# A change to a kernel

A Trainium2 kernel in Tile for eight cores. Each change is traced through the code before it is run; then its result is given, and at the end why.

## The inputs

From the reference program:

~~~python
D_MODEL = 1024
BATCH = 1
SEQ = 512
DEPTH = 1
MLA_HEADS = 8
MLA_Q_RANK = 384
MLA_KV_RANK = 256
MLA_NOPE = 64
MLA_ROPE = 32
MLA_V = 64
ROPE_BASE = 10000.0
DIFF_HEADS = 4
DIFF_D = 64
IN_SPLITS = (MLA_Q_RANK, MLA_KV_RANK, MLA_ROPE,
             2 * DIFF_HEADS * DIFF_D, 2 * DIFF_HEADS * DIFF_D, DIFF_HEADS * 2 * DIFF_D)
IN_WIDTH = sum(IN_SPLITS)
IN_OFFSETS = tuple(int(v) for v in np.cumsum(IN_SPLITS)[:-1])
REL_BUCKETS = 32
REL_MAX_DIST = 128
MEM_LEN = 256
MEM_HEADS = 4
MEM_HEAD_DIM = D_MODEL // MEM_HEADS
D_FF = 2816
Q_BLOCK = 128
ALPHA = (2.0 * DEPTH) ** 0.25
BETA = (8.0 * DEPTH) ** -0.25
LN_EPS = 1e-5
RMS_EPS = 1e-6
kernel_name = "hybrid_mla_diffattn_macaron_deepnorm"
~~~

The reference program's inputs, by name, type and shape, before any split over the cores:

~~~text
x: bfloat16 [1, 512, 1024]
mem: bfloat16 [1, 256, 1024]
rel_bias: bfloat16 [32, 8]
ffn1_w1: bfloat16 [1, 1024, 2816]
ffn1_w3: bfloat16 [1, 1024, 2816]
ffn1_w2: bfloat16 [1, 2816, 1024]
ln1_g: bfloat16 [1, 1024]
ln1_b: bfloat16 [1, 1024]
w_in: bfloat16 [1, 1024, 2208]
q_norm_g: bfloat16 [1, 384]
kv_norm_g: bfloat16 [1, 256]
w_q_b: bfloat16 [1, 384, 768]
w_kv_b: bfloat16 [1, 256, 1024]
lam_q1: bfloat16 [1, 64]
lam_k1: bfloat16 [1, 64]
lam_q2: bfloat16 [1, 64]
lam_k2: bfloat16 [1, 64]
diff_norm_g: bfloat16 [1, 128]
w_gate: bfloat16 [1, 1024, 2048]
b_gate: bfloat16 [1, 2048]
w_up_mla: bfloat16 [1, 512, 1024]
w_up_diff: bfloat16 [1, 512, 1024]
w_o: bfloat16 [1, 1024, 1024]
ln2_g: bfloat16 [1, 1024]
ln2_b: bfloat16 [1, 1024]
mem_w_q: bfloat16 [1, 1024, 1024]
mem_w_kv: bfloat16 [1, 1024, 2048]
mem_w_o: bfloat16 [1, 1024, 1024]
ln3_g: bfloat16 [1, 1024]
ln3_b: bfloat16 [1, 1024]
ffn2_w1: bfloat16 [1, 1024, 2816]
ffn2_w3: bfloat16 [1, 1024, 2816]
ffn2_w2: bfloat16 [1, 2816, 1024]
ln4_g: bfloat16 [1, 1024]
ln4_b: bfloat16 [1, 1024]
~~~

## The kernel

This version passes the check below.

~~~python
import math
import numpy as np
import concourse.bass as bass
from concourse import mybir
BF = mybir.dt.bfloat16
F16 = mybir.dt.float16
F32 = mybir.dt.float32
ALU = mybir.AluOpType
ACTF = mybir.ActivationFunctionType
AX = mybir.AxisListType
GROUPS = [list(range(8))]
SHARD = ("core_a", "core_b", "hbm")
ALPHA = 2.0 ** 0.25
NEG = -1e30
def input_shard_spec():
    return {
        "rel_bias": (None, SHARD),
        "ffn1_w1": (None, None, SHARD),
        "ffn1_w3": (None, None, SHARD),
        "ffn1_w2": (None, SHARD, None),
        "ffn2_w1": (None, None, SHARD),
        "ffn2_w3": (None, None, SHARD),
        "ffn2_w2": (None, SHARD, None),
        "w_gate": (None, None, SHARD),
        "b_gate": (None, SHARD),
        "w_q_b": (None, None, SHARD),
        "w_kv_b": (None, None, SHARD),
    }
def _bucket(n):
    n = np.maximum(n, 0)
    nf = np.maximum(n, 1).astype(np.float32)
    large = 16 + (np.log(nf / np.float32(16)) / np.float32(math.log(128 / 16)) * np.float32(16)).astype(np.int32)
    large = np.minimum(large, 31)
    return np.where(n < 16, n, large)
def _tables():
    p = np.arange(128)
    ident = np.eye(128, dtype=np.float32)
    same = (p[:, None] % 64 == p[None, :] % 64).astype(np.float32)
    avg = 0.5 * same
    dif = avg * np.where(p[:, None] < 64, 1.0, -1.0)
    anti = ident[::-1].copy()
    mask = np.where(p[:, None] >= p[None, :], 0.0, NEG)
    squares = np.concatenate([ident, avg, dif, anti, mask], axis=1).astype(np.float32)
    inv = 10000.0 ** (-np.arange(0, 32, 2, dtype=np.float32) / np.float32(32))
    ang = np.arange(512, dtype=np.float32)[:, None] * inv[None, :].astype(np.float32)
    cos, sin = np.cos(ang).astype(np.float32), np.sin(ang).astype(np.float32)
    sc = np.float32(96 ** -0.5)
    ropeq = np.concatenate([cos.T, cos.T, -sin.T, sin.T], axis=0) * sc
    ropek = np.concatenate([cos, cos, -sin, sin], axis=1)
    n = np.arange(640) * -1 + 511
    onehot = np.zeros((33, 640), np.float32)
    ok = n >= 0
    onehot[_bucket(n)[ok], np.nonzero(ok)[0]] = 1.0
    onehot[32, ~ok] = 1.0
    par = np.zeros((8, 128, 2), np.float32)
    for r in range(8):
        par[r, :, r % 2] = 0.5
    f = np.float32
    return squares.astype(f), ropeq.astype(f), ropek.astype(f), onehot.astype(f), par.astype(f)
def kernel(tc, ins, outs):
    nc = tc.nc
    out = outs[0]
    pe, dve, act, pool_e, sp = nc.tensor, nc.vector, nc.scalar, nc.gpsimd, nc.sync
    squares, ropeq, ropek, onehot, par = _tables()
    c_sq = nc.inline_tensor(squares, name="c_squares")
    c_rq = nc.inline_tensor(ropeq, name="c_ropeq")
    c_rk = nc.inline_tensor(ropek, name="c_ropek")
    c_oh = nc.inline_tensor(onehot, name="c_onehot")
    c_par = nc.inline_tensor(par, name="c_par")
    pid = sp.partition_id()
    def gate(dmas, after):
        for d in dmas:
            tc.add_manual_dep(d.ins, after.ins.name,
                              mybir.DependencyInfo(mybir.DependencyClass.Sync, mybir.DependencyReason.DATA), reason="prefetch window")
    with (
        tc.sbuf_pool(name="sb", bufs=1) as sb,
        tc.psum_pool(name="ps", bufs=1) as ps,
        tc.tile_pool(name="dr", bufs=1, space=bass.MemoryType.DRAM) as dr,
        tc.manual_schedule(),
    ):
        def st(name, shape, dt, tag=None):
            return sb.tile(shape, dt, name=name, tag=tag or name)
        def pt(name, shape, bank, dt=F32):
            return ps.tile(shape, dt, name=name, tag=f"bank{bank}")
        def kk(j):
            return j // 2 + 4 * (j % 2)
        warm = st("warm", [128, 512], BF)
        dve.memset(warm[:], 0.0)
        xs = st("xs", [128, 4, 1024], BF, tag="big_a")
        x_v = ins["x"][0].rearrange("(t p) d -> p t d", p=128)
        sqf = st("sqf", [128, 384], F32)
        def ffn_tiles(pfx):
            w13 = st(pfx + "_w13", [128, 8, 2, 352], BF, tag="w13")
            w2 = st(pfx + "_w2", [128, 3, 1024], BF, tag="w2")
            vs = [ins[f"{pfx}_w{i}"][0].rearrange("(k p) f -> p k f", p=128) for i in (1, 3)]
            return w13, w2, vs, ins[pfx + "_w2"][0]
        w13a, w2a, vs, v2 = ffn_tiles("ffn1")
        sp.dma_start(out=xs[:, :, 0:256], in_=x_v[:, :, 0:256])
        act.dma_start(out=sqf[:, 0:128], in_=c_sq[:, 0:128])
        for c in range(4):
            k0 = 2 * c
            sp.dma_start(out=w13a[:, k0:k0 + 2, 0, :], in_=vs[0][:, k0:k0 + 2, :])
            act.dma_start(out=w13a[:, k0:k0 + 2, 1, :], in_=vs[1][:, k0:k0 + 2, :])
            if c < 3:
                sp.dma_start(out=xs[:, :, 256 * c + 256:256 * c + 512], in_=x_v[:, :, 256 * c + 256:256 * c + 512])
        sp.dma_start(out=w2a[:, 0:2, :], in_=v2[0:256, :].rearrange("(k p) d -> p k d", p=128))
        sp.dma_start(out=w2a[0:96, 2, :], in_=v2[256:352, :])
        ohb = st("ohb", [33, 640], BF, tag="th0")
        pool_e.dma_start(out=ohb[:], in_=c_oh[:, :])
        relb = st("relb", [33, 1], BF)
        pool_e.memset(relb[:], NEG)
        pool_e.dma_start(out=relb[0:32, :], in_=ins["rel_bias"][:, :])
        pool_e.dma_start(out=sqf[:, 128:384], in_=c_sq[:, 128:384])
        jmb = st("jmb", [128, 256], BF)
        pool_e.dma_start(out=jmb[:], in_=c_sq[:, 384:640])
        gvec = st("gvec", [56, 128], BF)
        row = 0
        grow = {}
        for nm in ("ln1_g", "ln1_b", "ln2_g", "ln2_b", "ln3_g", "ln3_b", "q_norm_g", "kv_norm_g", "diff_norm_g", "b_gate"):
            n = ins[nm].shape[1] // 128
            pool_e.dma_start(out=gvec[row:row + n, :], in_=ins[nm][0].rearrange("(k p) -> k p", p=128))
            grow[nm] = row
            row += n
        lamv = st("lamv", [128, 4, 64], BF)
        for i, nm in enumerate(("lam_q1", "lam_k1", "lam_q2", "lam_k2")):
            pool_e.dma_start(out=lamv[:, i, :], in_=ins[nm][0:1, :].broadcast_to([128, 64]))
        mems = st("mems", [128, 2, 1024], BF, tag="wA")
        sp.dma_start(out=mems[:], in_=ins["mem"][0].rearrange("(t p) d -> p t d", p=128))
        wmk = st("wmk", [128, 8, 128], BF, tag="r1")
        wmv = st("wmv", [128, 8, 128], BF, tag="r2")
        wmkv_v = ins["mem_w_kv"][0].rearrange("(k p) f -> p k f", p=128)
        sp.dma_start(out=wmk[:], in_=wmkv_v[:, :, bass.ds(pid * 128, 128)])
        sp.dma_start(out=wmv[:], in_=wmkv_v[:, :, bass.ds(pid * 128 + 1024, 128)])
        gsb = st("gsb", [1, 640], BF, tag="th1")
        gdr = dr.tile([1, 640], BF, name="gdr")
        hank = st("hank", [128, 512], BF)
        g0 = gdr[:]
        def bias_table():
            for i in range(2):
                gps = pt(f"gps{i}", [1, 320], 6 + i)
                pe.matmul(gps[:], lhsT=relb[:], rhs=ohb[:, i * 320:(i + 1) * 320], start=True, stop=True)
                dve.tensor_copy(gsb[:, i * 320:(i + 1) * 320], gps[:])
            sp.dma_start(out=gdr[:], in_=gsb[:])
            base_loads()
        xown = st("xown", [128, 512], BF)
        x_rows = ins["x"][0, bass.ds(pid * 64, 64), :]
        winc = st("winc", [128, 8, 672], BF)
        win_v = ins["w_in"][0].rearrange("(k p) f -> p k f", p=128)
        wqk = st("wqk", [128, 8, 128], BF)
        wvd = st("wvd", [128, 8, 128], BF)
        wqb = st("wqb", [128, 3, 96], BF)
        wkvb = st("wkvb", [128, 2, 128], BF)
        rqt = st("rqt", [128, 512], F32)
        rkt = st("rkt", [128, 64], F32)
        part = st("part", [128, 2], F32)
        def base_loads():
            sp.dma_start(out=xown[0:64, :], in_=x_rows[:, 0:512])
            sp.dma_start(out=xown[64:128, :], in_=x_rows[:, 512:1024])
            for k0 in range(0, 8, 2):
                sp.dma_start(out=winc[:, k0:k0 + 2, :], in_=win_v[:, k0:k0 + 2, 0:672])
            sp.dma_start(out=hank[:], in_=bass.AP(tensor=g0.tensor, offset=g0.offset, ap=[[1, 128], [1, 512]]))
            sp.dma_start(out=rkt[64:128, :], in_=c_rk[bass.ds(pid * 64, 64), :])
            sp.dma_start(out=part[:], in_=c_par[bass.ds(pid, 1), :, :].rearrange("o p t -> (o p) t"))
            sp.dma_start(out=wqk[:, :, 0:64], in_=win_v[:, :, bass.ds(pid * 64 + 672, 64)])
            sp.dma_start(out=wqk[:, :, 64:128], in_=win_v[:, :, bass.ds(pid * 64 + 1184, 64)])
        paced = []
        def bulk(out_ap, in_ap, after=None, pace=True):
            d = sp.dma_start(out=out_ap, in_=in_ap)
            if pace and len(paced) >= 3:
                gate([d], paced[-3])
            if after is not None:
                gate([d], after)
            paced.append(d)
        idb = st("idb", [128, 128], BF)
        dve.tensor_copy(idb[:], sqf[:, 0:128])
        idh = st("idh", [128, 128], F16)
        dve.tensor_copy(idh[:], sqf[:, 0:128])
        a_hi = float(np.float16(ALPHA))
        a_lo = float(np.float16(ALPHA - a_hi))
        alh = st("alh", [128, 2, 128], F16)
        dve.tensor_scalar(out=alh[:, 0, :], in0=sqf[:, 0:128], scalar1=a_hi, scalar2=None, op0=ALU.mult)
        dve.tensor_scalar(out=alh[:, 1, :], in0=sqf[:, 0:128], scalar1=a_lo, scalar2=None, op0=ALU.mult)
        avg = sqf[:, 128:256]
        dif = sqf[:, 256:384]
        wps = pt("wps", [128, 512], 0)
        for i in range(5):
            pe.matmul(wps[:], lhsT=warm[:, 0:128], rhs=warm[:], start=True, stop=True)
        onesd = st("onesd", [128, 128], BF)
        pool_e.memset(onesd[:], 1.0 / 128)
        onesh = st("onesh", [128, 128], F16)
        pool_e.memset(onesh[:], 1.0)
        dq = st("dq", [128, 512], F16)
        dk = st("dk", [128, 512], F16)
        pool_e.memset(dq[64:128, :], 0.0)
        pool_e.memset(dk[64:128, :], 0.0)
        xT = st("xT", [128, 8, 512], BF, tag="big_b")
        def x_chunk(k):
            tp = pt(f"xtp{k}", [128, 4, 128], 6 + k % 2, BF)
            for t in range(4):
                pe.transpose(tp[:, t, :], xs[:, t, k * 128:(k + 1) * 128], idb[:])
            src = tp[:].rearrange("p t c -> p (t c)")
            if k % 2 == 0:
                dve.tensor_copy(xT[:, k, :], src)
            else:
                act.copy(xT[:, k, :], src)
        LANDED = ((0, 0, 256), (1, 0, 128), (1, 128, 256))
        HB = ((4, 1), (0, 4), (5, 3))
        PIECES = ((0, 256), (256, 128), (384, 128))
        def receivers(nm):
            return [st(f"{nm}rcv{q}", [128, 8, w], BF, tag=f"rcv{q}") for q, (_, w) in enumerate(PIECES)]
        MS = ((0, 128), (128, 128), (256, 96))
        def ffn(rhs, w13, w2, nm, cc, sems, rcv, before=None):
            hp = [[pt(f"{nm}h{m}{i}", [128, 512], 2 * m + i) for i in range(2)] for m in range(3)]
            for ks in (range(0, 4), range(4, 8)):
                order = [(k, m) for k in ks for m in range(3)] if ks[0] == 0 else [(k, m) for m in range(3) for k in ks]
                for k, m in order:
                    if before is not None:
                        before(k, m)
                    o, n = MS[m]
                    j = k if nm == "f1" else (4, 0, 1, 2, 3, 5, 6, 7)[k]
                    for i in range(2):
                        pe.matmul(hp[m][i][0:n, :], lhsT=w13[:, k if nm == "f1" else kk(j), i, o:o + n], rhs=rhs(j),
                                  start=k == 0, stop=k == 7)
            aT = st(nm + "aT", [128, 3, 512], BF, tag="aT")
            sl = st(nm + "sl", [128, 3, 512], BF, tag="sl")
            for m in range(3):
                n = MS[m][1]
                act.activation(sl[0:n, m, :], hp[m][0][0:n, :], ACTF.Silu)
                dve.tensor_tensor(out=aT[0:n, m, :], in0=hp[m][1][0:n, :], in1=sl[0:n, m, :], op=ALU.mult)
            outs_ = []
            for q, (c0, w) in enumerate(PIECES):
                snd = st(f"{nm}snd{q}", [128, 8, w], BF, tag=f"snd{q}")
                per = min(512 // w, 4)
                for g in range(0, 8 // per, 2):
                    ops = [pt(f"{nm}o{q}{g + e}", [128, per, w], (6, 7, 0, 1)[g + e] if q == 0 else ((2, 3), (6, 7))[q - 1][e]) for e in range(2)]
                    for ms in ((0, 1), (2,)):
                        for e, op in enumerate(ops):
                            for s in range(per):
                                t0 = (per * (g + e) + s) * 64
                                for m in ms:
                                    n = MS[m][1]
                                    for h in range(2):
                                        pe.matmul(op[h * 64:(h + 1) * 64, s, :], lhsT=aT[0:n, m, t0:t0 + 64],
                                                  rhs=w2[0:n, m, h * 512 + c0:h * 512 + c0 + w],
                                                  start=m == 0 and s == 0, stop=m == 2, skip_group_check=True)
                    for e, op in enumerate(ops):
                        dst = snd[:, per * (g + e):per * (g + e + 1), :]
                        if e == 0:
                            act.activation(dst, op[:], ACTF.Copy, scale=0.5)
                        else:
                            evac = dve.tensor_scalar(out=dst, in0=op[:], scalar1=0.5, scalar2=None, op0=ALU.mult)
                inc = cc.remote_dma_broadcast_einops(rcv[q][:], snd[:], remote_sem=sems[q], rearrange="R p S f -> S p R f")
                cc.wait_inc(sems[q], inc, acquire=[rcv[q][:]])
            return evac
        half = st("halfc", [128, 1], F32)
        pool_e.memset(half[:], -0.5)
        epsv = st("epsv", [128, 3], F32)
        pool_e.memset(epsv[:, 0:1], 0.0)
        pool_e.memset(epsv[:, 1:2], 1e-5)
        pool_e.memset(epsv[:, 2:3], 1e-6)
        warm_count = [0]
        def keep_warm(n):
            if n:
                wps = pt(f"wps{warm_count[0]}", [128, 512], 0)
                warm_count[0] += 1
                for _ in range(n):
                    pe.matmul(wps[:], lhsT=idb[:], rhs=warm[:], start=True, stop=True)
        def norm(ys, nm, fill=(lambda: None, lambda: None), cols=((0, 0, 256), (1, 0, 256))):
            n = len(cols)
            bs = st(f"{nm}bs", [128, n, 6], F32, tag=f"bs{n}")
            sp_ = pt(nm + "sps", [128, 2], 6)
            pe.matmul(sp_[:], lhsT=avg, rhs=epsv[:, 0:2], start=True, stop=False, skip_group_check=True)
            for i, (q, c0, c1) in enumerate(cols):
                dve.bn_stats(out=bs[:, i, :], in_=ys[q][:, c0:c1])
            mv = st(nm + "mv", [128, 2], F32, tag="mv")
            dve.bn_aggr(out=mv[:], in_=bs[:].rearrange("p a b -> p (a b)"))
            fill[0]()
            pe.matmul(sp_[:], lhsT=avg, rhs=mv[:], start=False, stop=True, skip_group_check=True)
            mp_ = pt(nm + "mps", [128, 1], 3)
            pe.matmul(mp_[:], lhsT=avg, rhs=mv[:, 0:1], start=True, stop=True)
            mean = mp_
            fill[1]()
            d2 = st(nm + "d2", [128, 1], F32, tag="d2")
            act.activation(d2[:], sp_[:, 0:1], ACTF.Square, bias=mv[:, 0:1], scale=-1.0)
            std = st(nm + "std", [128, 1], F32, tag="std")
            act.activation(std[:], sp_[:, 1:2], ACTF.Sqrt, bias=d2[:], scale=1.0)
            rstd = st(nm + "rstd", [128, 1], F32, tag="rstd")
            def finish():
                dve.reciprocal(out=rstd[:], in_=std[:])
            return mean, rstd, finish
        def table(func):
            wsil = st(f"tab{len(tabs)}", [128, 1], F32, tag="tab")
            tabs.append(0)
            act.activation(wsil[:], ones1[:], func)
        tabs = []
        ones1 = st("ones1", [128, 1], F32)
        pool_e.memset(ones1[:], 1.0)
        def ln_T(ys, nm, gi, bi, fill=None, **kw):
            mean, rstd, finish = norm(ys, nm, fill or (lambda: None, lambda: keep_warm(5)), **kw)
            finish()
            nmr = st(nm + "nmr", [128, 1], F32, tag="nmr")
            dve.scalar_tensor_tensor(out=nmr[:], in0=mean[:], scalar=-1.0, in1=rstd[:], op0=ALU.mult, op1=ALU.mult)
            xh = st(nm + "xh", [128, 512], F16, tag="xh")
            dve.tensor_scalar(out=xh[:, 0:256], in0=ys[0], scalar1=mean[:], scalar2=rstd[:], op0=ALU.subtract, op1=ALU.mult)
            act.activation(xh[:, 256:512], ys[1], ACTF.Identity, bias=nmr[:], scale=rstd[:])
            tps = [pt(nm + f"tp{i}", [128, n], bank, F16) for i, (n, bank) in enumerate(((256, 7), (128, 6), (64, 3), (64, 2)))]
            hT = st(nm + "hT", [128, 8, 64], F16)
            for b in range(3):
                pe.transpose(tps[b // 2][:, (b % 2) * 128:(b % 2) * 128 + 128], xh[:, b * 128:(b + 1) * 128], idh[:])
            for h in range(2):
                r = slice(h * 64, h * 64 + 64)
                pe.transpose(tps[2 + h][:], xh[r, 384:512], idh[r, r])
            gains = [gT[:, o:o + 8].rearrange("p (h b) -> p b h", h=2)[:, 0:2, :].rearrange("p b (h o) -> p b h o", o=1).broadcast_to([128, 2, 2, 64]) for o in (gi, bi)]
            hm = st(nm + "hm", [128, 2, 2, 64], F32, tag="hm")
            dve.tensor_tensor(out=hm[:], in0=tps[0][:].rearrange("p (b h t) -> p b h t", b=2, h=2), in1=gains[0], op=ALU.mult)
            dve.tensor_tensor(out=hT[:, 0:4, :].rearrange("p (b h) t -> p b h t", h=2), in0=hm[:], in1=gains[1], op=ALU.add)
            for j in (4, 7, 5, 6):
                k = kk(j)
                src, g, o = tps[(1, 1, 2, 3)[j - 4]][:, (j == 5) * 64:(j == 5) * 64 + 64], gT[:, gi + k:gi + k + 1], gT[:, bi + k:bi + k + 1]
                if j == 7:
                    dve.tensor_scalar(out=hT[:, j, :], in0=src, scalar1=g, scalar2=o, op0=ALU.mult, op1=ALU.add)
                else:
                    op = act.activation(hT[:, j, :], src, ACTF.Identity, bias=o, scale=g)
            hT_ops.append(op)
            if nm != "l1":
                keep_warm(3)
            return hT
        hT_ops = []
        def residual(yt, hT, start=True):
            for q in range(2):
                for b in (2 * q, 2 * q + 1):
                    for a in range(2):
                        for h in range(2):
                            pe.matmul(yt[q][h * 64:(h + 1) * 64, (b % 2) * 128:(b % 2) * 128 + 128],
                                      lhsT=hT[:, 2 * b + h, :], rhs=alh[:, a, :],
                                      start=start and b % 2 == 0 and a == 0, stop=False, skip_group_check=True)
        def reduce8(yt, rcv, pieces=range(len(PIECES)), start=False):
            for q in pieces:
                c0, w = PIECES[q]
                for r in range(8):
                    pe.matmul(yt[c0 // 256][:, c0 % 256:c0 % 256 + w], lhsT=idb[:], rhs=rcv[q][:, r, :], start=start and r == 0 and c0 % 256 == 0, stop=r == 7, skip_group_check=True)
        gT = st("gT", [128, 56], F32)
        bgh = st("bgh", [128, 2], F32)
        dgs = st("dgs", [128, 1], F32)
        lt = st("lt", [128, 2, 64], F32)
        ls = st("ls", [128, 2], F32)
        def side():
            gtp = pt("gtp", [128, 56], 7, BF)
            pe.transpose(gtp[:], gvec[:], idb[0:56, 0:56])
            dve.tensor_copy(gT[:], gtp[:])
            dve.tensor_scalar(out=dgs[:], in0=gT[:, grow["diff_norm_g"]:grow["diff_norm_g"] + 1], scalar1=0.4, scalar2=None, op0=ALU.mult)
            dve.tensor_scalar(out=bgh[:], in0=gT[:, 54:56], scalar1=0.5, scalar2=None, op0=ALU.mult)
            dve.tensor_tensor(out=lt[:, 0, :], in0=lamv[:, 0, :], in1=lamv[:, 1, :], op=ALU.mult)
            dve.tensor_tensor(out=lt[:, 1, :], in0=lamv[:, 2, :], in1=lamv[:, 3, :], op=ALU.mult)
            dve.tensor_reduce(out=ls[:], in_=lt[:], op=ALU.add, axis=AX.X)
        def x_ahead(k, m):
            if (k, m) == (3, 2):
                bias_table()
            if (k, m) == (4, 2):
                side()
            if m != 0:
                return
            for c in ((0, 1) if k == 0 else (k + 1, k + 2) if k in (1, 3, 5) else ()):
                x_chunk(c)
        rcv1 = receivers("f1")
        kvA = st("kvA", [128, 8, 512], F16, tag="big_a")
        hAt = st("hA", [128, 2, 8, 4, 64], F16, tag="wB")
        hA = [hAt[:, i] for i in range(2)]
        cA = st("cA", [128, 8, 6, 64], F16)
        def hAj(j):
            return hA[j // 4][:, :, j % 4, :]
        def send_h(cc, dst, hT, sems):
            for i, (j0, d) in enumerate(dst):
                n = d.shape[2]
                inc = cc.remote_dma_broadcast_einops(d.rearrange("p r j t -> p r (j t)"),
                                                     hT[:, j0:j0 + n, :].rearrange("p j t -> p (j t)"),
                                                     remote_sem=sems[i], repeat="R p f -> S p R f")
                cc.wait_inc(sems[i], inc, acquire=[d])
        with tc.collective(replica_groups=GROUPS, shared_outs=[r[:] for r in rcv1] + [hAt[:], cA[:], kvA[:]], sems=7) as cc:
            p_sent = ffn(lambda k: xT[:, k, :], w13a, w2a, "f1", cc, cc.sems[0:3], rcv1, before=x_ahead)
            jb = jmb[:, 0:128]
            mkb = jmb[:, 128:256]
            y1 = [pt(f"y1{q}", [128, 256], 4 + q)[:] for q in range(2)]
            for q in range(2):
                for a in range(2):
                    pe.matmul(y1[q], lhsT=alh[:, a, :], rhs=xown[:, q * 256:(q + 1) * 256], start=a == 0, stop=False, skip_group_check=True)
            mT = st("mT", [128, 8, 256], BF, tag="wg0")
            def mem_turn(bank, t, k0, n):
                tp = pt(f"mtp{bank}", [128, n, 128], bank, BF)
                for k in range(n):
                    pe.transpose(tp[:, k, :], mems[:, t, (k0 + k) * 128:(k0 + k + 1) * 128], idb[:])
                return mT[:, k0:k0 + n, t * 128:(t + 1) * 128], tp[:]
            mkv = st("mkv", [128, 512], F16)
            le = st("le", [128, 2], F32)
            table(ACTF.Sqrt)
            gate([sp.dma_start(out=wvd[:], in_=win_v[:, :, bass.ds((pid // 2) * 128 + 1696, 128)])], p_sent)
            gate([sp.dma_start(out=wqb[:], in_=ins["w_q_b"][0].rearrange("(k p) f -> p k f", p=128))], p_sent)
            gate([sp.dma_start(out=wkvb[:], in_=ins["w_kv_b"][0].rearrange("(k p) f -> p k f", p=128))], p_sent)
            gate([sp.dma_start(out=rqt[64:128, :], in_=c_rq[:, :])], p_sent)
            wgs = st("wgs", [128, 8, 256], BF)
            gate([sp.dma_start(out=wgs[:], in_=ins["w_gate"][0].rearrange("(k p) f -> p k f", p=128))], p_sent)
            wu = st("wu", [128, 8, 1024], BF, tag="wA")
            wu_v = [ins[nm][0].rearrange("(k p) f -> p k f", p=128) for nm in ("w_up_mla", "w_up_diff")]
            for k in range(2):
                bulk(wu[:, k, :], wu_v[0][:, k, :], p_sent, False)
            sq_v = {nm: ins[nm][0].rearrange("(k p) f -> p k f", p=128) for nm in ("w_o", "mem_w_q", "mem_w_o")}
            reduce8(y1, rcv1)
            late = [mem_turn(1, 1, 0, 4), mem_turn(0, 0, 0, 8)]
            def mem_evac():
                act.copy(*late[0])
                dve.tensor_copy(*late[1])
            def mem_rest():
                dve.tensor_copy(*mem_turn(2, 1, 4, 4))
                mem_ps.append(mem_values())
                mem_keys(range(4))
            def mem_values():
                mvp = pt("mvp", [128, 2, 128], 1)
                for t in range(2):
                    for k in range(8):
                        pe.matmul(mvp[:, t, :], lhsT=mT[:, k, t * 128:(t + 1) * 128], rhs=wmv[:, k, :], start=k == 0, stop=k == 7)
                return mvp
            mkp_ = []
            def mem_keys(ks):
                if not mkp_:
                    mkp_.append(pt("mkp", [128, 256], 0))
                mkp = mkp_[0]
                for k in ks:
                    pe.matmul(mkp[:], lhsT=wmk[:, k, :], rhs=mT[:, k, :], start=k == 0, stop=k == 7)
            mem_ps = []
            h1T = ln_T(y1, "l1", grow["ln1_g"], grow["ln1_b"], (mem_evac, mem_rest), cols=LANDED)
            mem_keys(range(4, 8))
            act.copy(mkv[:, 256:512], mem_ps[0][:].rearrange("p a b -> p (a b)"))
            act.copy(mkv[:, 0:256], mkp_[0][:])
            send_h(cc, ((0, hA[0]), (4, hA[1])), h1T, cc.sems[3:5])
            bulk(wu[:, 2, :], wu_v[0][:, 2, :], hT_ops[-1], False)
            cpa = pt("cpa", [128, 384], 2)
            cpb = pt("cpb", [128, 384], 3)
            for j in range(8):
                pe.matmul(cpa[0:64, 0:384], lhsT=h1T[:, j, :], rhs=winc[:, kk(j), 0:384], start=j == 0, stop=j == 7)
                pe.matmul(cpb[64:128, 0:288], lhsT=h1T[:, j, :], rhs=winc[:, kk(j), 384:672], start=j == 0, stop=j == 7)
            wq = st("wq", [128, 3, 128], F16)
            wk = st("wk", [128, 2, 128], F16)
            for b in range(3):
                g = gT[:, grow["q_norm_g"] + b:grow["q_norm_g"] + b + 1]
                dve.tensor_scalar(out=wq[:, b, 0:96], in0=wqb[:, b, :], scalar1=g, scalar2=None, op0=ALU.mult)
                dve.tensor_scalar(out=wq[:, b, 96:112], in0=wqb[:, b, 80:96], scalar1=g, scalar2=None, op0=ALU.mult)
                dve.tensor_scalar(out=wq[:, b, 112:128], in0=wqb[:, b, 64:80], scalar1=g, scalar2=None, op0=ALU.mult)
            for b in range(2):
                g = gT[:, grow["kv_norm_g"] + b:grow["kv_norm_g"] + b + 1]
                dve.tensor_scalar(out=wk[:, b, :], in0=wkvb[:, b, :], scalar1=g, scalar2=None, op0=ALU.mult)
            wkm = st("wkm", [128, 2, 128], F16)
            for b in range(2):
                for i in range(2):
                    dve.tensor_scalar(out=wkm[:, b, i * 64:i * 64 + 64], in0=wk[:, b, 64:128], scalar1=part[:, i:i + 1], scalar2=None, op0=ALU.mult)
            scr = st("scr", [128, 384], BF)
            ss = st("ss", [128, 1], F32)
            act.activation(scr[64:128, 0:256], cpb[64:128, 0:256], ACTF.Square, scale=256 ** -0.5, accum_out=ss[64:128, :])
            act.activation(scr[0:64, :], cpa[0:64, :], ACTF.Square, scale=384 ** -0.5, accum_out=ss[0:64, :])
            cstd = st("cstd", [128, 1], F32)
            act.activation(cstd[:], ss[:], ACTF.Sqrt, bias=epsv[:, 2:3], scale=1.0)
            cn = st("cn", [128, 384], F16)
            dve.memset(cn[64:128, 256:320], 0.0)
            kr1 = st("kr1", [128, 32], F32)
            kr2 = st("kr2", [128, 32], F32)
            dve.tensor_tensor(out=kr1[64:128, :], in0=cpb[64:128, 256:288], in1=rkt[64:128, 0:32], op=ALU.mult)
            dve.tensor_tensor(out=kr2[64:128, 0:16], in0=cpb[64:128, 272:288], in1=rkt[64:128, 32:48], op=ALU.mult)
            dve.tensor_tensor(out=kr2[64:128, 16:32], in0=cpb[64:128, 256:272], in1=rkt[64:128, 48:64], op=ALU.mult)
            for i in range(2):
                pool_e.tensor_tensor(out=cn[64:128, 320 + 32 * i:352 + 32 * i], in0=kr1[64:128, :], in1=kr2[64:128, :], op=ALU.add)
            rc = st("rc", [128, 1], F32)
            dve.reciprocal(out=rc[:], in_=cstd[:])
            dve.tensor_scalar(out=cn[0:64, 0:384], in0=cpa[0:64, 0:384], scalar1=rc[0:64, :], scalar2=None, op0=ALU.mult)
            act.activation(cn[64:128, 0:256], cpb[64:128, 0:256], ACTF.Copy, scale=rc[64:128, :])
            act.activation(le[:], ls[:], ACTF.Exp)
            keep_warm(2)
            qps = pt("qps", [128, 512], 6)
            kps = pt("kps", [128, 512], 7)
            def diff_qk(js):
                for j in js:
                    pe.matmul(qps[0:64, :], lhsT=wqk[:, kk(j), 0:64], rhs=hAj(j), start=j == 0, stop=j == 7)
                    pe.matmul(kps[64:128, :], lhsT=wqk[:, kk(j), 64:128], rhs=hAj(j), start=j == 0, stop=j == 7)
            diff_qk(range(0, 5))
            ctp = pt("ctp", [128, 3, 128], 1, F16)
            for b in range(3):
                pe.transpose(ctp[:, b, :], cn[:, b * 128:(b + 1) * 128], idh[:])
            cT = st("cT", [128, 384], F16)
            c_sent = dve.tensor_copy(cT[:], ctp[:].rearrange("p a b -> p (a b)"))
            inc = cc.remote_dma_broadcast_einops(cA[:].rearrange("p r j t -> p r (j t)"), cT[:],
                                                 remote_sem=cc.sems[5], repeat="R p f -> S p R f")
            cc.wait_inc(cc.sems[5], inc, acquire=[cA[:]])
            inc = cc.remote_dma_broadcast_einops(kvA[:], mkv[:], remote_sem=cc.sems[6], repeat="R p f -> S p R f")
            cc.wait_inc(cc.sems[6], inc, acquire=[kvA[:]])
        nlam = st("nlam", [128, 1], F32)
        dve.scalar_tensor_tensor(out=nlam[:], in0=le[:, 1:2], scalar=-0.2, in1=le[:, 0:1], op0=ALU.add, op1=ALU.subtract)
        g4 = st("g4", [128, 2, 512], BF)
        for k in range(3, 8):
            bulk(wu[:, k, :], wu_v[k // 4][:, k % 4, :], c_sent)
        wo = st("wo", [128, 8, 1024], BF, tag="wg0")
        for k in range(6):
            bulk(wo[:, k, :], sq_v["w_o"][:, k, :])
        wmq = st("wmq", [128, 8, 1024], BF, tag="wg1")
        w13b, w2b, vs, v2 = ffn_tiles("ffn2")
        g_sent_ = []
        def load_ffn2():
            for i in range(2):
                for k0 in range(0, 8, 2):
                    bulk(w13b[:, k0:k0 + 2, i, :], vs[i][:, k0:k0 + 2, :], g_sent_[0], False)
            bulk(w2b[:, 0:2, :], v2[0:256, :].rearrange("(k p) d -> p k d", p=128), g_sent_[0], False)
            bulk(w2b[0:96, 2, :], v2[256:352, :], g_sent_[0], False)
        S_BANKS = (4, 5, 0)
        class Unit:
            def __init__(self, n_, nm, i, qT, kT, vv, extra, dst, obank):
                self.idx, self.nm, self.i, self.qT, self.kT, self.vv, self.extra, self.dst, self.obank = n_, nm + str(i), i, qT, kT, vv, extra, dst, obank
                self.n = (i + 1) * 128
            def scores(self):
                i, n = self.i, self.n
                self.s = pt(self.nm + "s", [128, 512], S_BANKS[self.idx % 3])
                pe.matmul(self.s[:, 0:n], lhsT=self.qT[:, i * 128:(i + 1) * 128], rhs=self.kT[:, 0:n], start=True, stop=False, skip_group_check=True)
                self.extra(self.s, i, n)
            def peak(self):
                n = self.n
                self.m = st(self.nm + "nm", [128, 1], F32, tag=f"nm{self.idx % 3}")
                dve.tensor_reduce(out=self.m[:], in_=self.s[:, 0:n], op=ALU.max, axis=AX.X, negate=True)
            def soft(self):
                n = self.n
                self.p = st(self.nm + "p", [128, 512], F16, tag=f"p{self.idx % 3}")
                self.l = st(self.nm + "l", [128, 1], F32, tag=f"l{self.idx % 3}")
                act.activation(self.p[:, 0:n], self.s[:, 0:n], ACTF.Exp, bias=self.m[:], scale=1.0, accum_out=self.l[:])
            def rescale(self):
                rl = st(self.nm + "rl", [128, 1], F32, tag=f"rl{self.idx % 2}")
                dve.reciprocal(out=rl[:], in_=self.l[:])
                self.dg = st(self.nm + "dg", [128, 128], F16, tag=f"dg{self.idx % 2}")
                dve.tensor_scalar(out=self.dg[:], in0=idh[:], scalar1=rl[:], scalar2=None, op0=ALU.mult)
            def turn(self):
                self.tp = pt(self.nm + "tp", [128, 512], 6 + self.idx % 2)
                for b in range(self.i + 1):
                    pe.matmul(self.tp[:, b * 128:(b + 1) * 128], lhsT=self.p[:, b * 128:(b + 1) * 128], rhs=self.dg[:], start=True, stop=True)
            def flip(self):
                self.pT = st(self.nm + "pT", [128, 512], F16, tag=f"pT{self.idx % 2}")
                if self.i == 2 and self.idx >= 4:
                    act.copy(self.pT[:, 0:self.n], self.tp[:, 0:self.n])
                else:
                    dve.tensor_copy(self.pT[:, 0:self.n], self.tp[:, 0:self.n])
            def out(self):
                i = self.i
                op = pt(self.nm + "o", [128, 128], self.obank)
                for b in range(i + 1):
                    pe.matmul(op[:], lhsT=self.vv[:, b, :], rhs=self.pT[:, b * 128:(b + 1) * 128], start=b == 0, stop=b == i)
                o_ops.append(act.copy(self.dst[:, 2 * i:2 * i + 2, :].rearrange("p s t -> p (s t)"), op[:]))
        o_ops = []
        diff_qk(range(5, 8))
        act.activation(dq[0:64, :], qps[0:64, :], ACTF.Copy, scale=0.125)
        dve.tensor_copy(dk[0:64, :], kps[64:128, :])
        vps = pt("vps", [128, 4, 128], 1)
        def values(ts):
            for t in ts:
                for j in range(8):
                    for h in range(2):
                        pe.matmul(vps[h * 64:(h + 1) * 64, t, :], lhsT=hA[j // 4][:, 2 * t + h, j % 4, :], rhs=wvd[:, kk(j), :], start=j == 0, stop=j == 7)
        values((0, 1))
        vD = st("vD", [128, 4, 128], F16)
        oD = st("oD", [128, 8, 64], F16)
        rD = st("rD", [128, 8, 64], F16)
        oM = st("oM", [128, 8, 64], F16)
        rM = st("rM", [128, 8, 64], F16)
        mq = st("mq", [128, 512], F16)
        mk = st("mk", [128, 512], F16)
        vM = st("vM", [128, 4, 128], F16)
        def diff_bias(sp_, i, n):
            pe.matmul(sp_[:, 0:n], lhsT=jb, rhs=hank[:, 512 - n:512], start=False, stop=True, skip_group_check=True)
        def causal(sp_, i, n):
            pe.matmul(sp_[:, i * 128:n], lhsT=idb[:], rhs=mkb, start=False, stop=True, skip_group_check=True)
        def mla_qk():
            pool_e.tensor_copy(mk[64:128, :].rearrange("p (r t) -> p r t", r=8), cA[64:128, :, 5, :])
            qp = pt("qp", [128, 512], 2)
            for b in range(3):
                pe.matmul(qp[:], lhsT=wq[:, b, :], rhs=cA[:, :, 2 * b, :], start=b == 0, stop=b == 2)
            U[0].rescale()
            U[0].turn()
            kp = pt("kp", [128, 512], 3)
            for b in range(2):
                pe.matmul(kp[:], lhsT=wk[:, b, :], rhs=cA[:, :, 2 * b + 1, :], start=b == 0, stop=b == 1)
            return qp, kp
        def mla_v():
            vmp = pt("vmp", [128, 4, 128], 1)
            for t in range(4):
                for b in range(2):
                    for h in range(2):
                        pe.matmul(vmp[h * 64:(h + 1) * 64, t, :], lhsT=cA[:, 2 * t + h, 2 * b + 1, :], rhs=wkm[:, b, :], start=b == 0, stop=b == 1)
            return vmp
        units = [Unit(e, "d", i, dq, dk, vD, diff_bias, oD, 3) for e, i in enumerate((3, 2, 1, 0))]
        units += [Unit(4 + e, "m", i, mq, mk, vM, causal, oM, (1, 1, 1, 2)[e]) for e, i in enumerate((3, 2, 1, 0))]
        od = st("od", [128, 4, 64], F32)
        hBt = st("hB", [128, 4096], F16, tag="winc")
        hB = {}
        for j0, n in HB:
            hB[j0] = hBt[:, j0 * 512:(j0 + n) * 512].rearrange("p (r j t) -> p r j t", r=8, j=n)
        def hBj(j):
            j0 = 0 if j < 4 else 4 if j == 4 else 5
            return hB[j0][:, :, j - j0, :]
        rcv2 = receivers("f2")
        rG = st("rG", [128, 2, 8, 64], F16)
        oA = st("oA", [128, 2, 8, 256], BF, tag="big_b")
        with tc.collective(replica_groups=GROUPS, shared_outs=[rD[:], rM[:], hBt[:], oA[:], rG[:]] + [r[:] for r in rcv2], sems=13) as cc:
            U = units
            N = len(U)
            for e in range(3):
                U[e].scores()
                if e < 2:
                    U[e].peak()
                    U[e].soft()
            values((2, 3))
            sG = st("sG", [128, 2, 8, 64], F16)
            gps_ = {}
            g_ops = []
            todo = [(g, j) for g in range(2) for j in range(8)]
            def gate_part(n):
                for _ in range(n):
                    g, j = todo.pop(0)
                    if j == 0:
                        gps_[g] = pt(f"gate{g}", [128, 512], 2 + g)
                    pe.matmul(gps_[g][:], lhsT=wgs[:, kk(j), g * 128:(g + 1) * 128], rhs=hAj(j), start=j == 0, stop=j == 7)
                    if j == 7:
                        g_ops.append(act.activation(sG[:, g], gps_[g][:].rearrange("p (r t) -> p r t", r=8), ACTF.Tanh, bias=bgh[:, g:g + 1], scale=0.5))
                    if j == 7 and g == 1:
                        send_gate(1)
            def send_gate(g):
                g_sem = cc.sems[(11, 9)[g]]
                inc = cc.remote_dma_broadcast_einops(rG[:, g], sG[:, g], remote_sem=g_sem, rearrange="R p S f -> S p R f")
                cc.wait_inc(g_sem, inc, acquire=[rG[:, g]])
            qp, kp = mla_qk()
            act.copy(vD[:], vps[:])
            for t in range(N + 1):
                if 0 < t < N:
                    U[t].turn()
                if t == 0:
                    act.copy(mk[0:64, :], kp[0:64, :])
                if t + 2 < N:
                    U[t + 2].peak()
                    U[t + 2].soft()
                if t + 1 < N:
                    U[t + 1].rescale()
                if t < N:
                    U[t].flip()
                if t == 0:
                    dve.tensor_tensor(out=mq[64:128, :], in0=qp[64:128, :], in1=rqt[64:128, :], op=ALU.mult)
                    act.activation(mq[0:64, :], qp[0:64, :], ACTF.Copy, scale=96 ** -0.5)
                    vmp = mla_v()
                if t == 1:
                    act.copy(vM[:], vmp[:])
                if t == N:
                    dve.scalar_tensor_tensor(out=od[:], in0=rD[:, 1::2, :], scalar=nlam[:], in1=rD[:, 0::2, :], op0=ALU.mult, op1=ALU.add)
                if t == 7:
                    gate_part(1)
                if t >= 1:
                    U[t - 1].out()
                if t + 3 < N:
                    U[t + 3].scores()
                if 1 <= t <= 6:
                    gate_part(2 if t < 6 else 1)
                if t >= 1:
                    if t - 1 in (3, 7):
                        r, o, i = (rD, oD, 0) if t - 1 == 3 else (rM, oM, 1)
                        inc = cc.remote_dma_broadcast_einops(r[:], o[:], remote_sem=cc.sems[i], rearrange="R p S f -> S p R f")
                        cc.wait_inc(cc.sems[i], inc, acquire=[r[:]])
                        if i == 0:
                            send_gate(0)
            osq = st("osq", [128, 256], BF)
            act.activation(osq[:], od[:].rearrange("p a b -> p (a b)"), ACTF.Square)
            gate_part(2)
            oss = pt("oss", [128, 2], 4)
            for a in range(2):
                pe.matmul(oss[:, a:a + 1], lhsT=osq[:, a * 128:(a + 1) * 128], rhs=onesd[:, 0:1], start=True, stop=True)
            ove = st("ove", [128, 2], F32)
            dve.tensor_scalar(out=ove[:], in0=oss[:], scalar1=1e-6, scalar2=None, op0=ALU.add)
            ors = st("ors", [128, 2], F32)
            pool_e.tensor_tensor(out=ors[:], in0=ove[:], in1=half[:].broadcast_to([128, 2]), op=ALU.pow)
            gate_part(2)
            g_sent = g_ops[-1]
            g_sent_.append(g_sent)
            bulk(wo[:, 6:8, :], sq_v["w_o"][:, 6:8, :], o_ops[-1], False)
            wmo = st("wmo", [128, 8, 1024], BF, tag="wB")
            for w, nm in ((wmq, "mem_w_q"), (wmo, "mem_w_o")):
                for k in range(0, 8, 2):
                    bulk(w[:, k:k + 2, :], sq_v[nm][:, k:k + 2, :], g_sent, False)
            load_ffn2()
            for i, nm in enumerate(("ln4_g", "ln4_b")):
                for h in range(2):
                    sp.dma_start(out=g4[h * 64:(h + 1) * 64, i, :], in_=ins[nm][0:1, h * 512:(h + 1) * 512].broadcast_to([64, 512]))
            y2 = [pt(f"y2{q}", [128, 256], 4 + q)[:] for q in range(2)]
            omp = st("omp", [128, 4, 64], F16)
            dve.tensor_tensor(out=omp[:], in0=rM[:, 0::2, :], in1=rM[:, 1::2, :], op=ALU.add)
            odg = st("odg", [128, 2, 128], F16)
            orb = pt("orb", [128, 256], 2)
            odn = st("odn", [128, 4, 64], F16)
            def diff_norm():
                for a in range(2):
                    dve.tensor_scalar(out=odg[:, a, :], in0=idh[:], scalar1=ors[:, a:a + 1], scalar2=None, op0=ALU.mult)
                    pe.matmul(orb[:, a * 128:(a + 1) * 128], lhsT=onesh[:], rhs=odg[:, a, :], start=True, stop=True)
                dve.scalar_tensor_tensor(out=odn[:].rearrange("p a b -> p (a b)"), in0=od[:].rearrange("p a b -> p (a b)"), scalar=dgs[:],
                                         in1=orb[:], op0=ALU.mult, op1=ALU.mult)
            def project(yt, zT, w, pairs):
                for j, q in pairs:
                    for h in range(2):
                        pe.matmul(yt[q][h * 64:(h + 1) * 64, :], lhsT=zT[:, j, :],
                                  rhs=w[:, j, h * 512 + q * 256:h * 512 + q * 256 + 256],
                                  start=False, stop=j == 7, skip_group_check=True)
            def up(i, src, between=lambda: None):
                yps = []
                for q in range(2):
                    yp = pt(f"up{i}{q}", [128, 4, 64], (6, 1, 7, 0)[2 * i + q])
                    for m in range(q, 8, 2):
                        for b in range(4):
                            pe.matmul(yp[:, m // 2, :], lhsT=wu[:, 4 * i + b, m * 128:(m + 1) * 128], rhs=src[:, b, :], start=b == 0, stop=b == 3)
                    yps.append(yp)
                    if q == 0:
                        between()
                return yps
            def gated(i, yps, z, q):
                dve.scalar_tensor_tensor(out=z[:, q::2, :], in0=rG[:, q, 4 * i:4 * i + 4, :],
                                         scalar=1.0, in1=yps[q][:], op0=ALU.add, op1=ALU.mult)
            z0, z = [st(nm, [128, 8, 64], F16) for nm in ("z0", "z1")]
            u0 = up(0, omp, diff_norm)
            u1 = up(1, odn)
            residual(y2, h1T)
            for q in range(2):
                gated(0, u0, z0, q)
                gated(1, u1, z, q)
                s_ = slice(q, 8, 2)
                dve.tensor_tensor(out=z[:, s_, :], in0=z0[:, s_, :], in1=z[:, s_, :], op=ALU.add)
            project(y2, z, wo, [(j, q) for j in (0, 2, 4, 6) for q in range(2)] + [(j, q) for q in range(2) for j in (1, 3, 5, 7)])
            table(ACTF.Sqrt)
            h2T = ln_T(y2, "l2", grow["ln2_g"], grow["ln2_b"])
            table(ACTF.Exp)
            mqT = st("mqT", [128, 8, 64], F16)
            mqp = [pt(f"mqp{g}", [128, 4, 64], 2 + g) for g in range(2)]
            y3 = [pt(f"y3{q}", [128, 256], 4 + q)[:] for q in range(2)]
            mnm = st("mnm", [128, 2], F32)
            mp = st("mp", [128, 2, 256], F16)
            ml = st("ml", [128, 2], F32)
            mrl = st("mrl", [128, 2], F32)
            mpT = st("mpT", [128, 2, 2, 128], F16)
            moT = st("moT", [128, 8, 64], F16)
            dg = [st(f"mdg{a}", [128, 128], F16) for a in range(2)]
            rb = st("mrb", [128, 2, 128], F32, tag="hm")
            def mem_scores(a):
                msp = pt(f"msp{a}", [128, 256], (1, 0)[a])
                for c in range(2):
                    for h in range(2):
                        m = 2 * (2 * a + h) + c
                        pe.matmul(msp[h * 64:(h + 1) * 64, :], lhsT=mqT[:, m, :], rhs=kvA[:, m, 0:256], start=c == 0, stop=c == 1)
                dve.tensor_reduce(out=mnm[:, a:a + 1], in_=msp[:], op=ALU.max, axis=AX.X, negate=True)
                act.activation(mp[:, a, :], msp[:], ACTF.Exp, bias=mnm[:, a:a + 1], scale=1.0, accum_out=ml[:, a:a + 1])
            for g in range(2):
                for ms, js in [((0, 1, 2, 3), range(0, 4)), ((0, 1, 2, 3), range(4, 8))] if g == 0 else [((4, 5), range(8)), ((6, 7), range(8))]:
                    if ms[0] == 6:
                        mem_scores(0)
                    for m in ms:
                        for j in js:
                            pe.matmul(mqp[g][:, m % 4, :], lhsT=wmq[:, kk(j), m * 128:(m + 1) * 128], rhs=h2T[:, j, :],
                                      start=j == 0 and m % 4 == 0, stop=j == 7, skip_group_check=True)
                dve.tensor_scalar(out=mqT[:, 4 * g:4 * g + 4, :], in0=mqp[g][:], scalar1=1.0 / 16, scalar2=None, op0=ALU.mult)
            def mem_turn(a):
                mtp = pt(f"mtp_{a}", [128, 2, 128], 2 + a)
                for c in range(2):
                    pe.matmul(mtp[:, c, :], lhsT=mp[:, a, c * 128:(c + 1) * 128], rhs=idh[:], start=True, stop=True)
                act.copy(mpT[:, a, :, :], mtp[:])
                dve.reciprocal(out=mrl[:, a:a + 1], in_=ml[:, a:a + 1])
                dve.tensor_scalar(out=dg[a][:], in0=idh[:], scalar1=mrl[:, a:a + 1], scalar2=None, op0=ALU.mult)
            def rowsum(a):
                mrp = pt(f"mrp{a}", [128, 128], (1, 0)[a])
                pe.matmul(mrp[:], lhsT=onesh[:], rhs=dg[a][:], start=True, stop=True)
                act.copy(rb[:, a, :], mrp[:])
            def mem_out(a):
                mop = pt(f"mop{a}", [128, 4, 64], 6 + a)
                if a == 0:
                    rowsum(a)
                for m in range(4 * a, 4 * a + 4):
                    hd = m // 2
                    for c in range(2):
                        pe.matmul(mop[:, m % 4, :], lhsT=kvA[:, m, 256 + c * 128:256 + (c + 1) * 128],
                                  rhs=mpT[:, a, c, (hd % 2) * 64:(hd % 2) * 64 + 64], start=c == 0, stop=c == 1)
                if a == 1:
                    rowsum(a)
                dve.tensor_tensor(out=moT[:, 4 * a:4 * a + 4, :].rearrange("p (h c) t -> p h c t", c=2), in0=mop[:].rearrange("p (h c) t -> p h c t", c=2),
                                  in1=rb[:, a, :].rearrange("p (h o t) -> p h o t", h=2, o=1).broadcast_to([128, 2, 2, 64]), op=ALU.mult)
            mem_turn(0)
            mem_scores(1)
            mem_out(0)
            residual(y3, h2T)
            mem_turn(1)
            project(y3, moT, wmo, [(0, q) for q in range(2)])
            mem_out(1)
            project(y3, moT, wmo, [(j, q) for j in (1, 2, 3) for q in range(2)] + [(j, q) for q in range(2) for j in range(4, 8)])
            table(ACTF.Sqrt)
            h3T = ln_T(y3, "l3", grow["ln3_g"], grow["ln3_b"])
            table(ACTF.Silu)
            send_h(cc, [(j0, hB[j0]) for j0, _ in HB], h3T, cc.sems[2:4] + cc.sems[10:11])
            keep_warm(2)
            ffn(hBj, w13b, w2b, "f2", cc, cc.sems[4:7], rcv2)
            table(ACTF.Sqrt)
            y4 = [pt(f"y4{q}", [128, 256], 4 + q)[:] for q in range(2)]
            xo = st("xo", [128, 512], F32)
            xo3 = st("xo3", [128, 512], BF)
            reduce8(y4, rcv2, (0, 1), True)
            residual(y4, h3T, False)
            reduce8(y4, rcv2, (2,))
            mean, rstd, finish = norm(y4, "l4", cols=LANDED)
            for i, (o, n) in enumerate(((0, 128), (128, 128), (256, 256))):
                q, c, s = o // 256, slice(o % 256, o % 256 + n), slice(o, o + n)
                dve.scalar_tensor_tensor(out=xo[:, s], in0=y4[q][:, c], scalar=mean[:], in1=g4[:, 0, s], op0=ALU.subtract, op1=ALU.mult)
                if i == 0:
                    finish()
                dve.scalar_tensor_tensor(out=xo3[:, s], in0=xo[:, s], scalar=rstd[:], in1=g4[:, 1, s], op0=ALU.mult, op1=ALU.add)
                o_sem = cc.sems[(7, 12, 8)[i]]
                inc = cc.remote_dma_broadcast_einops(oA[:, q, :, c], xo3[:, s], remote_sem=o_sem, repeat="R p f -> S p R f")
                cc.wait_inc(o_sem, inc, acquire=[oA[:, q, :, c]])
        ov = out[0].rearrange("(r t) (h q c) -> h q t r c", r=8, h=2, q=2)
        for q in range(2):
            sp.dma_start(out=ov[0, q], in_=oA[0:64, q])
            act.dma_start(out=ov[1, q], in_=oA[64:128, q])
~~~

## The check

Each version is built for the chip and then run in the instruction-level simulator with its race detector on. The run must end, and the outputs must be finite and agree with the reference within bounds. A version can fail by a data race, a semaphore race, a deadlock, NaN or inf, wrong values, a read of memory that it has not written, or a refusal by the build. The simulator fills memory that was never written with NaN and refuses most reads of bytes that still belong to an earlier tile. Tile gives a tile its slot at its first write; tiles of one tag take their slots in the order in which the code first writes them, while other ready work may be reordered; a deadlock over slots is found when the kernel is built. The race detector takes semaphore waits and drains, with what follows from them, as order. Queue order serves between TensorE's matmuls and transposes, except in the row-tile case below; on another engine it does not order a compute instruction's write after an earlier compute instruction's read, whatever the distance. It also counts as data races, when nothing orders them, two engines on one PSUM bank and 32-partition quadrant, reads included; two matmuls from different row tiles of one tiling mode into one bank and quadrant; and two Pool instructions in which different Q7 cores both read or both write the same 16 partitions, the cores being counted from each operand's start partition. A wait on an engine's compute instruction covers its earlier compute instructions. Most reads of SBUF or PSUM bytes last written under another tensor's name are refused, padding included.

## Change 1, to the kernel above

~~~diff
--- before.py
+++ after.py
@@ -2,6 +2,7 @@
 import numpy as np
 import concourse.bass as bass
 from concourse import mybir
+from concourse.replica_groups import get_dma_mask_from_physical, logical_to_physical_core_id
 BF = mybir.dt.bfloat16
 F16 = mybir.dt.float16
 F32 = mybir.dt.float32
@@ -806,15 +807,23 @@
             residual(y4, h3T, False)
             reduce8(y4, rcv2, (2,))
             mean, rstd, finish = norm(y4, "l4", cols=LANDED)
+            o_parts = []
             for i, (o, n) in enumerate(((0, 128), (128, 128), (256, 256))):
                 q, c, s = o // 256, slice(o % 256, o % 256 + n), slice(o, o + n)
                 dve.scalar_tensor_tensor(out=xo[:, s], in0=y4[q][:, c], scalar=mean[:], in1=g4[:, 0, s], op0=ALU.subtract, op1=ALU.mult)
                 if i == 0:
                     finish()
                 dve.scalar_tensor_tensor(out=xo3[:, s], in0=xo[:, s], scalar=rstd[:], in1=g4[:, 1, s], op0=ALU.mult, op1=ALU.add)
-                o_sem = cc.sems[(7, 12, 8)[i]]
-                inc = cc.remote_dma_broadcast_einops(oA[:, q, :, c], xo3[:, s], remote_sem=o_sem, repeat="R p f -> S p R f")
-                cc.wait_inc(o_sem, inc, acquire=[oA[:, q, :, c]])
+                o_parts.append((oA[:, q, :, c], xo3[:, s], cc.sems[(7, 12, 8)[i]]))
+            for arm in tc.SwitchCoreId([mybir.EngineType.Pool]):
+                me = arm.logical % 8
+                cores = [logical_to_physical_core_id(arm.logical - me + r, arm.node_id_4, trn_type="TRN2") for r in range(8)]
+                masks = [get_dma_mask_from_physical(c, cores[0]) for c in cores]
+                for dst, src, sem in o_parts:
+                    cc.remote_dma(dst[:, me, :], src, remote_sem=sem, pid=cores[0] % 8, routing_id=arm.pa.rid, dma_engine_mask=masks[me])
+                if me == 0:
+                    for dst, src, sem in o_parts:
+                        cc.wait_inc(sem, sum(bin(k).count("1") for k in masks), acquire=[dst])
         ov = out[0].rearrange("(r t) (h q c) -> h q t r c", r=8, h=2, q=2)
         for q in range(2):
             sp.dma_start(out=ov[0, q], in_=oA[0:64, q])
~~~

### Trace

1. The diff, hunk by hunk.
 - Import hunk: adds `get_dma_mask_from_physical` and `logical_to_physical_core_id`. It touches no buffer.
 - Loop hunk: the three-trip output loop keeps its two vector operations per trip. It now appends `(oA[:, q, :, c], xo3[:, s], cc.sems[...])` to `o_parts`, and loses one broadcast and one `wait_inc` per trip. It touches `xo3`, `oA` (tag `big_b`) and sems 7, 12, 8.
 - New `SwitchCoreId([Pool])` block: each arm issues three `cc.remote_dma` into `dst[:, me, :]`. Only the arm with `me == 0` calls `cc.wait_inc`.
 - The output stores after the collective are untouched.

2. The loop by hand.
 - i=0: o=0, n=128, so q=0, c=0:128, s=0:128, sem 7.
 - i=1: o=128, so q=0, c=128:256, s=128:256, sem 12.
 - i=2: o=256, n=256, so q=1, c=0:256, s=256:512, sem 8.
 The three destinations `oA[:, q, :, c]` have shapes [128,8,128], [128,8,128] and [128,8,256]. Together they cover all of [128,2,8,256] once. The sources are [128,128], [128,128] and [128,256]. `dst[:, me, :]` drops the rank dimension, so its shape equals the source's in each case.

3. Is `xo3` complete before it is sent? All three `xo3` writes are by the vector engine and are traced before the arms. `finish()` still runs in trip 0 before the first read of `rstd`. The sends name `xo3[:, s]` as their source, so the dependency tracker sees the read after the write. Nothing later in the program writes `xo3`, so the source cannot be overwritten during a send.

4. Who receives? In the old code, `remote_dma_broadcast_einops(..., repeat="R p f -> S p R f")` delivered each rank's piece to every rank, so `oA` filled on all eight cores. In the new code every arm gives `pid=cores[0] % 8`.
 - Arm me=0: `cores` runs over logical 0..7 of the group, and the target is the physical core of rank 0. It writes `oA[:, q, 0, c]` on rank 0.
 - Arm me=3: `arm.logical - 3 + r` again starts at rank 0. The target is rank 0 and the slot is `oA[:, q, 3, c]`.
 - Arm me=7: same target, slot 7.
 This is a gather to rank 0. On rank 0 all eight slots of each piece are written once, in disjoint places. On ranks 1 to 7 no line of the new version writes any byte of `oA`.

5. Do the semaphore counts on rank 0 agree? The sender of rank me uses `dma_engine_mask=masks[me]`. If each engine named in the mask adds one, each of sems 7, 12 and 8 gets the sum of the popcounts over the eight ranks. The wait asks for `sum(bin(k).count("1") for k in masks)`, which is that same sum. The Trainium skill (DMA: Bandwidth & Descriptors) says that only the full count means all data has landed, and warns against in-flight transfers sharing a semaphore whose intermediate value is used. Here each piece has its own semaphore, and the wait is for everything on it. How `remote_dma` counts internally is not printed, but the two expressions are consistent.

6. Can those semaphores be met by other increments? Sems 0 and 1 serve `rD` and `rM`; 2, 3 and 10 serve `hBt`; 4 to 6 serve `rcv2`; 9 and 11 serve `rG`; 7, 8 and 12 serve the output only. With `sems=13` these are indices 0 to 12, each with one purpose. No other send of this collective names them.

7. Can rank 0 wait for ever? Its three sends precede its waits in its own arm. The other ranks reach their sends without needing anything from rank 0's last wait, since all earlier exchanges are complete by then. Ranks 1 to 7 drop their waits altogether. No cycle appears in the printed lines.

8. Which waits went with the removed block? On every rank, `cc.wait_inc(o_sem, inc, acquire=[oA[:, q, :, c]])` ordered the arrival. Now only arm 0 has it. What reads `oA` afterwards? These lines, outside the switch and outside the collective:
 `sp.dma_start(out=ov[0, q], in_=oA[0:64, q])`
 `act.dma_start(out=ov[1, q], in_=oA[64:128, q])`
 No condition on the rank surrounds them, so all eight cores execute four stores from `oA`.

9. What do ranks 1 to 7 find there? `oA` is `st("oA", [128, 2, 8, 256], BF, tag="big_b")`, 2·8·256·2 = 8192 bytes per partition. The earlier tile of that tag is `xT`, [128, 8, 512] BF, also 8·512·2 = 8192 bytes, and the pool has `bufs=1`. The two coincide byte for byte. `xT` was fully written by `x_chunk` copies. So on ranks 1 to 7 the bytes of `oA` were last written under the name `xT`, and the first store reads them.

10. Does something else give those bytes to `oA` first? `shared_outs=[..., oA[:], ...]` lists the tile on entry, which announces it as a target of remote writes but stores no data into it. A memset of `oA` exists nowhere. On these ranks `wait_inc` with `acquire` is not executed. How the framework treats a shared output that never receives data is not printed, but the check refuses most reads of bytes last written under another tensor's name.

11. Would the result survive if the read were allowed? Ranks 1 to 7 would store transposed input `x` as their output, finite but unrelated to the result. Only a check confined to rank 0's output, together with a lenient read rule, would let it through.

12. Remaining place: legality of the new sends. They move SBUF to SBUF with equal dtype BF, and the partition dimension stays dim 0. The routing arguments come from the arm. No PSUM operand or extra space is involved.

13. Weighing. The rank-0 side is consistent in shapes, slots and counts. The certain fault lies on the other seven ranks: unconditional stores of an `oA` whose bytes still belong to `xT`. It does not depend on schedule, and it comes before any comparison of values. The forecast is a refused read of stale memory at the output stores; wrong values would be the next candidate.

Verdict before the run: it reads memory that it has not written, or goes out of bounds (chance of passing: 22 in 100).

### Result

The version read memory that it had not written, or went out of bounds.

~~~text
concourse.bass_interp.WorkerFailure: Worker process crashed during simulation: 2 (exit code 1), 3 (exit code 1), 5 (exit code 1), 6 (exit code 1), 7 (exit code 1), 8 (exit code 1)
Worker 2 raised RuntimeError: Attempt to read data for sbuf tensor oA_810 (id: 103) accessed memory that's potentially conflicting with
- xT_190 (line 83, id: 37)
(The other workers' errors are in this exception's `raised`, and on stderr.)
~~~

## Why change 1 failed

Another version passed the same check. Against the failing version:

~~~diff
--- before.py
+++ after.py
@@ -379,6 +379,8 @@
                 cc.wait_inc(sems[i], inc, acquire=[d])
         with tc.collective(replica_groups=GROUPS, shared_outs=[r[:] for r in rcv1] + [hAt[:], cA[:], kvA[:]], sems=7) as cc:
             p_sent = ffn(lambda k: xT[:, k, :], w13a, w2a, "f1", cc, cc.sems[0:3], rcv1, before=x_ahead)
+            oA = st("oA", [128, 2, 8, 256], BF, tag="big_b")
+            pool_e.memset(oA[:], 0.0)
             jb = jmb[:, 0:128]
             mkb = jmb[:, 128:256]
             y1 = [pt(f"y1{q}", [128, 256], 4 + q)[:] for q in range(2)]
@@ -601,7 +603,6 @@
             return hB[j0][:, :, j - j0, :]
         rcv2 = receivers("f2")
         rG = st("rG", [128, 2, 8, 64], F16)
-        oA = st("oA", [128, 2, 8, 256], BF, tag="big_b")
         with tc.collective(replica_groups=GROUPS, shared_outs=[rD[:], rM[:], hBt[:], oA[:], rG[:]] + [r[:] for r in rcv2], sems=13) as cc:
             U = units
             N = len(U)
~~~

The change turns each output broadcast into a gather. Every arm sends `dst[:, me, :]` with `pid=cores[0] % 8`, so all three pieces from all eight ranks land in the `oA` of the first core of the group. On the other seven no line writes `oA`.

The stores `in_=oA[0:64, q]` and `in_=oA[64:128, q]` stand after the switch under no rank condition, so those cores read it too. `oA` shares tag `big_b` with `xT` in a pool of `bufs=1`; both take 8192 bytes per partition, and `x_chunk` wrote them as `xT`. The message names exactly this pair, for worker 2. The deciding rule, that most reads of bytes last written under another name are refused, comes from the check and the message.

In the kernel before the change the same stores were protected by `repeat="R p f -> S p R f"`, which filled `oA` on every core.

The repair's `pool_e.memset(oA[:], 0.0)`, with `oA` declared after the first `ffn`, writes the bytes under the new name. It silences the check: seven cores now store zeros instead of stale `x`, still not the result, and the pass shows that the comparison accepts that. On a chip (not run) the read is an ordinary one and the gathered core is unaffected, but the other seven would store stale `x`.

The trace in hindsight. Step 9 decided it, resting on step 4's count of who receives.

Step 7 is false in "Ranks 1 to 7 drop their waits altogether". `wait_inc` only declares a count, and the join pads the other arms up to the largest total, so the later `oA` stores on those ranks are held for it as well; what is missing there is data, not a wait. Its conclusion of no hang stands. Step 8, in taking the ordering as arm 0's alone, and step 10, in "is not executed", make the same mistake: the call executes nothing on any core, and what it declares reaches the other ranks' later stores through the join.

Step 5 left the counting inside `remote_dma` open, and step 10 the treatment of an unfilled shared output. The message settles the second: listing `oA[:]` in `shared_outs` did not count as a write. The repaired version's pass supports the first in the simulator, since it keeps the same sends and totals.

To carry over. When a broadcast becomes a gather to one core, check every unconditional later read of the destination on the cores that no longer receive, and which tile of the same tag last wrote those bytes.
